# A change to a kernel

A Trainium2 kernel in Tile for eight cores. Each change is traced through the code before it is run; then its result is given, and at the end why.

## The inputs

From the reference program:

~~~python
D_MODEL = 1024
BATCH = 1
SEQ = 2048
DEPTH = 1
CHUNK = 64
N_META = 16
HEAD_DIM = 64
N_Q_HEADS = 16
N_KV_HEADS = 2
Q_PER_KV = N_Q_HEADS // N_KV_HEADS
ATTN_WIDTH = N_Q_HEADS * HEAD_DIM
KV_WIDTH = N_KV_HEADS * HEAD_DIM
WINDOW = 128
WINDOW_CHUNKS = WINDOW // CHUNK
ROT_DIM = HEAD_DIM // 4
ROPE_THETA = 500000.0
POOL_WINDOWS = (2, 4, 8, 16)
N_POOL_GROUPS = len(POOL_WINDOWS)
POOL_WIDTH = D_MODEL
POOL_GROUP_DIM = POOL_WIDTH // N_POOL_GROUPS
MIX_WIDTH = ATTN_WIDTH + POOL_WIDTH
SPLIT_SIZES = (ATTN_WIDTH, KV_WIDTH, KV_WIDTH, ATTN_WIDTH, POOL_WIDTH, POOL_WIDTH)
IN_WIDTH = sum(SPLIT_SIZES)
SPLIT_POINTS = tuple(int(s) for s in np.cumsum(SPLIT_SIZES)[:-1])
EPS = 1e-6
NEG_INF = -1e30
kernel_name = "hymba_swa_sink_pool_hybrid"
_drawn_inputs = setup_float32
def setup_float32(seed: int = 0) -> dict:
    key = jax.random.key(0)
    ks = jax.random.split(key, 9)
    f32 = jnp.float32
    x = jax.random.normal(ks[0], (BATCH, SEQ, D_MODEL), f32)
    meta_tokens = jax.random.normal(ks[1], (N_META, D_MODEL), f32)
    norm_gain = 1.0 + 0.02 * jax.random.normal(ks[2], (DEPTH, D_MODEL), f32)
    w_in = jax.random.normal(ks[3], (DEPTH, D_MODEL, IN_WIDTH), f32) * (D_MODEL ** -0.5)
    attn_sinks = jax.random.normal(ks[4], (DEPTH, N_Q_HEADS), f32)
    w_pool = jax.random.normal(ks[5], (DEPTH, N_POOL_GROUPS, POOL_GROUP_DIM, POOL_GROUP_DIM), f32) * (POOL_GROUP_DIM ** -0.5)
    pool_scale = 1.0 + 0.1 * jax.random.normal(ks[6], (DEPTH, POOL_WIDTH), f32)
    w_out = jax.random.normal(ks[7], (DEPTH, MIX_WIDTH, D_MODEL), f32) * (MIX_WIDTH ** -0.5)
    final_norm_gain = 1.0 + 0.02 * jax.random.normal(ks[8], (D_MODEL,), f32)
    return {"x": x, "meta_tokens": meta_tokens, "norm_gain": norm_gain, "w_in": w_in,
            "attn_sinks": attn_sinks, "w_pool": w_pool, "pool_scale": pool_scale,
            "w_out": w_out, "final_norm_gain": final_norm_gain}
def setup_float32(seed=0):
    import zlib
    import numpy as np
    out = dict(_drawn_inputs(seed))
    spreads = {}
    factors = {'meta_tokens': 2.77, 'norm_gain': 5.472, 'attn_sinks': 8.0, 'final_norm_gain': 2.996}
    for name, (base, spread) in spreads.items():
        noise = np.random.default_rng([zlib.crc32(name.encode()), seed]).standard_normal(out[name].shape)
        drawn = base * np.exp(spread * noise) if base else spread * noise
        out[name] = jnp.asarray(drawn.astype(out[name].dtype))
    for name, factor in factors.items():
        out[name] = (out[name] * factor).astype(out[name].dtype)
    return out
def setup_inputs():
    return {k: jnp.asarray(v).astype(jnp.bfloat16) for k, v in setup_float32(0).items()}
~~~

## The kernel

This version passes the check below.

~~~python
import numpy as np
import ml_dtypes
from concourse import mybir, bass
from concourse.libnrt import PhysicalAddress
import concourse.libnrt as libnrt
BF = mybir.dt.bfloat16
F32 = mybir.dt.float32
ALU = mybir.AluOpType
ACTF = mybir.ActivationFunctionType
AX = mybir.AxisListType
E = mybir.EngineType
EPS = 1e-6
NC_ = 352
KH, KQ, KM = 0, 64, 320
ZH, ZQ, ZM, ZN = 0, 64, 320, 384
NS = 128
def input_shard_spec():
    return {}
def core_table():
    half = 8
    inv = 500000.0 ** (-np.arange(half, dtype=np.float64) * (2.0 / 16))
    tab = np.zeros((8, 128, 2 * NC_ + 128), np.float32)
    perm = np.zeros((128, 128))
    for p in range(128):
        d = p % 64
        q = p + 8 if d < 8 else (p - 8 if d < 16 else p)
        perm[q, p] = 1.0
    tab[:, :, 2 * NC_:] = perm
    stab = np.zeros((8, 128, NS + 2), np.float32)
    for r in range(8):
        pos = np.zeros(NC_)
        pos[KQ:KM] = 16 + 256 * r + np.arange(256)
        pos[KH:KQ] = (16 + 256 * r - 64 + np.arange(64)) if r else np.arange(64) % 16
        pos[KM:KM + 16] = np.arange(16)
        ang = pos[None, :] * inv[:, None]
        C = np.ones((128, NC_))
        S = np.zeros((128, NC_))
        for kv in range(2):
            b = kv * 64
            C[b:b + 8] = np.cos(ang)
            C[b + 8:b + 16] = np.cos(ang)
            S[b:b + 8] = -np.sin(ang)
            S[b + 8:b + 16] = np.sin(ang)
        tab[r, :, 0:NC_] = C
        tab[r, :, NC_:2 * NC_] = S
        sel = np.zeros((128, NS))
        for j in range(64):
            sel[j if r else 64 + j % 16, j] = 1.0
        for j in range(16):
            for w in range(2):
                sel[64 + j, 64 + 32 * w + j] = 1.0
        stab[r, :, 0:NS] = sel
        stab[r, :, NS + 1] = 1.0
        if r == 0:
            stab[r, 0:64, NS] = -1e30
            stab[r, 0:64, NS + 1] = -3.0
    return tab.astype(ml_dtypes.bfloat16), stab.astype(ml_dtypes.bfloat16)
CW = {}
def const_table():
    parts = []
    off = 0
    def add(name, arr):
        nonlocal off
        CW[name] = (off, arr.shape[1])
        off += arr.shape[1]
        parts.append(arr)
    p = np.arange(128)
    selm = np.zeros((128, 32))
    selm[:, 0:16] = 1.0
    add("selm", selm)
    mask8 = np.zeros((128, 8, 64))
    for pp in range(128):
        mask8[pp, pp % 8, :] = 1.0
    add("mask8", mask8.reshape(128, 512))
    for n in (64, 32):
        add(f"fold{n}", (p[:, None] % n == p[None, :n]).astype(np.float32))
    return np.concatenate(parts, axis=1).astype(ml_dtypes.bfloat16)
def target_of(arm, r0=0):
    return PhysicalAddress.from_phys(
        libnrt.logical_to_physical_core_id(arm.logical - arm.logical % 8 + r0, arm.node_id_4), node_id=arm.node_id_4
    )
def arrivals(arm):
    tot = 0
    for r in range(1, 8):
        a = target_of(arm, r)
        tot += bin(libnrt.get_dma_mask_from_physical(a.phys, arm.pa.phys)).count("1")
    return tot
def kernel(tc, ins, outs):
    nc = tc.nc
    out = outs[0]
    ctab = const_table()
    ptab, stab = core_table()
    cdram = nc.inline_tensor(ctab, name="const_tab")
    sdram = nc.inline_tensor(stab, name="sel_tab")
    pdram = nc.inline_tensor(ptab, name="core_tab")
    from contextlib import ExitStack
    with ExitStack() as st:
        sb = st.enter_context(tc.sbuf_pool(name="sb", bufs=1))
        wk = st.enter_context(tc.sbuf_pool(name="wk", bufs=2))
        psum = st.enter_context(tc.psum_pool(name="psum", bufs=4))
        psuml = st.enter_context(tc.psum_pool(name="psuml", bufs=4))
        def T(shape, dt, name, tag=None):
            return sb.tile(shape, dt, name=name, tag=tag) if tag else sb.tile(shape, dt, name=name)
        def PS(name, shape=(128, 512), dt=F32):
            return psum.tile(list(shape), dt, name=name, tag="ps")
        def PL(name, shape=(128, 512), dt=F32):
            return psuml.tile(list(shape), dt, name=name, tag="pl")
        st.enter_context(tc.manual_schedule(engines={E.PE, E.DVE, E.Activation, E.Pool}))
        x = ins["x"]
        win, wout, wpool = ins["w_in"], ins["w_out"], ins["w_pool"]
        pid = nc.sync.partition_id()
        xt = [T([128, 1024], BF, "xt0"), T([128, 1024], BF, "xt1"), T([128, 1024], BF, "xt2")]
        NCA = 0
        cst = T([128, ctab.shape[1]], BF, "cst")
        ident = T([128, 128], BF, "ident")
        ones = T([128, 128], BF, "ones")
        nc.vector.memset(ones[:], 1.0)
        pt = T([128, ptab.shape[2]], BF, "pt")
        st_ = T([128, stab.shape[2]], BF, "st_")
        def C(name):
            o, n = CW[name]
            return cst[:, o:o + n]
        def wcols(t, o, name, c0, n, eng=None, k0=0, k1=8):
            (eng or nc.sync).dma_start(out=t[:, k0:k1, o:o + n], in_=win[0, 128 * k0:128 * k1, c0:c0 + n].rearrange("(k p) n -> p k n", p=128))
        def wslab(name, c0, n):
            t = T([128, 8, n], BF, name, tag=name + "_")
            wcols(t, 0, name, c0, n)
            return t
        wq = [T([128, 8, 512], BF, f"wq{i}", tag=f"wq{i}_") for i in range(2)]
        wcols(wq[0], 0, "wq0", 0, 256, nc.scalar, 0, 5)
        nc.sync.dma_start(out=xt[0][:], in_=x[0, bass.ds(pid * 256, 128), :])
        gna = T([8, 128], BF, "gna")
        gps = T([8, 128], BF, "gps")
        nc.gpsimd.dma_start(out=gna[:], in_=ins["norm_gain"][0, :].rearrange("(k p) -> k p", p=128))
        nc.gpsimd.affine_select(out=ident[:], in_=ones[:], pattern=[[-1, 128]], compare_op=ALU.is_equal, fill=0.0, base=0, channel_multiplier=1)
        ident = ident[:]
        nc.sync.dma_start(out=xt[1][:], in_=x[0, bass.ds(pid * 256 + 128, 128), :])
        wcols(wq[0], 0, "wq0", 0, 256, None, 5, 8)
        nc.gpsimd.dma_start(out=xt[2][64:80, :], in_=ins["meta_tokens"][:, :])
        nc.sync.dma_start(out=st_[:], in_=sdram[bass.ds(pid, 1), :, :].rearrange("o p f -> (o p) f"))
        nc.sync.dma_start(out=xt[2][0:64, :], in_=x[0, bass.ds((pid * 256 + 1984) % 2048, 64), :])
        nc.gpsimd.dma_start(out=gps[:], in_=ins["pool_scale"][0, :].rearrange("(k p) -> k p", p=128))
        wkv = wslab("wkv", 1024, 256)
        wcols(wq[0], 256, "wq0", 256, 256)
        nc.sync.dma_start(out=pt[:], in_=pdram[bass.ds(pid, 1), :, :].rearrange("o p f -> (o p) f"))
        wcols(wq[1], 0, "wq1", 512, 512)
        sk = T([128, 16], BF, "sk")
        nc.sync.dma_start(out=sk[:], in_=ins["attn_sinks"][0, :].partition_broadcast(128))
        wu = [wslab("wu0", 2304, 512), wslab("wu1", 2816, 512)]
        nc.sync.dma_start(out=cst[:, NCA:], in_=cdram[:, NCA:])
        wg = [wslab("wg0", 1280, 512), wslab("wg1", 1792, 512)]
        wgp = [wslab("wgp0", 3328, 512), wslab("wgp1", 3840, 512)]
        wp = T([128, 4, 2, 256], BF, "wp")
        nc.sync.dma_start(out=wp[:], in_=wpool[0].rearrange("g (k p) d -> p g k d", p=128))
        woa = T([128, 8, 1024], BF, "woa")
        wor = wout[0]
        nc.sync.dma_start(out=woa[:], in_=wor[0:1024, :].rearrange("(k p) n -> p k n", p=128))
        wop = [T([128, 4, 1024], BF, "wop0"), T([128, 4, 1024], BF, "wop1")]
        for hh in range(2):
            nc.sync.dma_start(out=wop[hh][:], in_=wor[1024 + 512 * hh:1536 + 512 * hh, :].rearrange("(k p) n -> p k n", p=128))
        PIECES = [(0, 64), (64, 32), (96, 32), (128, 32), (160, 32), (192, 32), (224, 32)]
        xs, fgs = [], {}
        for i, (r0, n) in enumerate(PIECES):
            w = 1024 * n // 128
            xs.append(T([128, w], BF, f"xs{i}"))
            for g in range(128 // n):
                nc.sync.dma_start(out=xs[i][n * g:n * g + n, :], in_=x[0, bass.ds(pid * 256 + r0, n), w * g:w * g + w])
        for n in (64, 32):
            w = 1024 * n // 128
            fgs[n] = T([128, w], BF, f"fgs{n}")
            for g in range(128 // n):
                nc.sync.dma_start(out=fgs[n][n * g:n * g + n, :], in_=ins["final_norm_gain"][w * g:w * g + w].partition_broadcast(n))
        wz = T([128, 512], BF, "wz")
        nc.vector.memset(wz[:], 0.0)
        pwarm = PS("pwarm")
        def warm(n):
            for _ in range(n):
                nc.tensor.matmul(pwarm[:], wz[:, 0:128], wz[:], start=True, stop=True)
        warm(7)
        epst = T([128, 1], F32, "epst")
        nc.vector.memset(epst[:], EPS)
        mhalf = T([128, 1], F32, "mhalf")
        nc.vector.memset(mhalf[:], -0.5)
        zT = T([128, 8, ZN], BF, "zT", tag="zg")
        zN = T([128, 8, 272], BF, "zN")
        ss = T([128, 4], F32, "ss")
        sb2 = T([128, 4], F32, "sb2")
        rs = T([128, 4], F32, "rs")
        rsv = T([128, 4], F32, "rsv")
        nc.gpsimd.memset(rsv[:], 0.0)
        junk = T([128, 512], BF, "junk")
        junkv = T([128, 512], BF, "junkv")
        gains = T([128, 16], F32, "gains")
        selw = st_[0:80, 0:NS]
        def stats(t):
            n = 80 if t == 2 else 128
            nc.scalar.activation(junk[0:n, 0:512], xt[t][0:n, 0:512], ACTF.Square, scale=1.0 / 32, accum_out=ss[0:n, t:t + 1])
            nc.vector.scalar_tensor_tensor(junkv[0:n, 0:512], xt[t][0:n, 512:1024], 1.0 / 1024, xt[t][0:n, 512:1024], ALU.mult, ALU.mult, accum_out=sb2[0:n, t:t + 1])
        def rms(t):
            n = 80 if t == 2 else 128
            nc.vector.scalar_tensor_tensor(ss[0:n, t:t + 1], ss[0:n, t:t + 1], EPS, sb2[0:n, t:t + 1], ALU.add, ALU.add)
            nc.gpsimd.tensor_tensor(rs[0:n, t:t + 1], ss[0:n, t:t + 1], mhalf[0:n, :], ALU.pow)
        dhl = {}
        def diag(t):
            n = 80 if t == 2 else 128
            base = selw if t == 2 else ident
            dh = T([128, 128], BF, f"dh{t}")
            dl = T([128, 128], BF, f"dl{t}")
            nc.vector.tensor_scalar(dh[0:n, :], base, rs[0:n, t:t + 1], None, ALU.mult)
            nc.vector.scalar_tensor_tensor(dl[0:n, :], base, rs[0:n, t:t + 1], dh[0:n, :], ALU.mult, ALU.subtract)
            dhl[t] = (dh, dl)
        def flip(t):
            pf = PL if t else PS
            banks = [pf("pza", (128, 5, 128), BF) if t < 2 else pf("pza", (128, 4, 128)), pf("pzb", (128, 4, 128), BF if t < 2 else F32)]
            ka = 5 if t < 2 else 4
            for k in range(8):
                o = banks[0][:, k, :] if k < ka else banks[1][:, k - ka, :]
                xk = xt[t][0:80 if t == 2 else 128, k * 128:k * 128 + 128]
                if t == 2:
                    nc.tensor.matmul(o, xk, selw, start=True, stop=True)
                else:
                    nc.tensor.transpose(o, xk, ident)
            return banks, ka
        def dest(t, k0, k1):
            if t == 2:
                return zT[:, k0:k1, :].rearrange("p k (b c) -> p k b c", c=64)[:, :, 0:6:5, :]
            return zT[:, k0:k1, ZQ + t * 128:ZQ + t * 128 + 128]
        def evac(t, f):
            banks, ka = f
            ga = gains[:, 0:ka].unsqueeze(2)
            src = banks[0][:]
            if t == 2:
                ga = ga.unsqueeze(3).to_broadcast([128, ka, 2, 64])
                src = src.rearrange("p k (b c) -> p k b c", c=64)
            else:
                ga = ga.to_broadcast([128, ka, 128])
            nc.vector.tensor_tensor(dest(t, 0, ka), src, ga, ALU.mult)
            for k in range(ka, 8):
                src = banks[1][:, k - ka, :]
                if t == 2:
                    src = src.rearrange("p (b c) -> p b c", c=64)
                nc.scalar.mul(dest(t, k, k + 1).squeeze(1), src, gains[:, k:k + 1])
        stats(0)
        g16 = PL("g16", (128, 8), BF)
        nc.tensor.transpose(g16[:, 0:8], gna[:], ident[0:8, 0:8])
        nc.vector.tensor_copy(gains[:, 0:8], g16[:, 0:8])
        f0 = flip(0)
        evac(0, f0)
        rms(0)
        f1 = flip(1)
        evac(1, f1)
        stats(1)
        rms(1)
        diag(0)
        qT = T([128, 8, 256], BF, "qT")
        qst = {}
        def proj_q(ip, mid=None):
            pq = (PL if ip == 1 else PS)("pq", (128, 2, 256))
            for s in range(2):
                if s and mid:
                    mid()
                m = 2 * ip + s
                for k in range(8):
                    nc.tensor.matmul(pq[:, s, :], wq[m // 4][:, k, (m % 4) * 128:(m % 4) * 128 + 128], zT[:, k, ZQ:ZM], start=k == 0, stop=k == 7)
            qst[ip] = pq
        pq = PS("pq", (128, 2, 256))
        for c0 in (0, 128):
            for m in range(2):
                for k in range(8):
                    nc.tensor.matmul(pq[:, m, c0:c0 + 128], wq[0][:, k, m * 128:m * 128 + 128], zT[:, k, ZQ + c0:ZQ + c0 + 128], start=k == 0, stop=k == 7)
        qst[0] = pq
        f2 = flip(2)
        stats(2)
        evac(2, f2)
        rms(2)
        diag(1)
        diag(2)
        Ct, St = pt[:, 0:NC_], pt[:, NC_:2 * NC_]
        V = T([128, 5, 128], BF, "V")
        VC = T([128, 128], BF, "VC")
        pv = PS("pv", (128, 3, 128))
        def v_window(w):
            for k in range(8):
                nc.tensor.matmul(pv[:, w, :], zT[:, k, 128 * w:128 * w + 128], wkv[:, k, 128:256], start=k == 0, stop=k == 7)
        pk = PS("pk", (128, NC_))
        def k_cols(c0, n):
            for k in range(8):
                nc.tensor.matmul(pk[:, c0:c0 + n], wkv[:, k, 0:128], zT[:, k, c0:c0 + n], start=k == 0, stop=k == 7)
        v_window(1)
        k_cols(KQ, 256)
        proj_q(1)
        pR = PL("pR", (128, ZN))
        R = T([128, ZN], F32, "R")
        for t in (0, 1):
            for i, d in enumerate(dhl[t]):
                nc.tensor.matmul(pR[:, ZQ + 128 * t:ZQ + 128 * t + 128], ones, d[:], start=i == 0, stop=i == 1)
        for c0, z0 in ((0, ZH), (64, ZM)):
            for i, d in enumerate(dhl[2]):
                nc.tensor.matmul(pR[:, z0:z0 + 64], ones[0:80, :], d[0:80, c0:c0 + 64], start=i == 0, stop=i == 1)
        nc.scalar.copy(R[:], pR[:])
        v_window(0)
        v_window(2)
        for c0, n in ((KH, 64), (KM, 32)):
            k_cols(c0, n)
        kraw = T([128, NC_], BF, "kraw")
        nc.gpsimd.tensor_copy(rsv[0:64, 0:1], rs[0:64, 2:3])
        nc.gpsimd.tensor_copy(rsv[64:128, 0:1], rs[0:64, 0:1])
        nc.gpsimd.tensor_copy(rsv[0:64, 1:2], rs[64:128, 0:1])
        nc.gpsimd.tensor_copy(rsv[64:128, 1:2], rs[0:64, 1:2])
        nc.gpsimd.tensor_copy(rsv[0:64, 2:3], rs[64:128, 1:2])
        nc.gpsimd.tensor_copy(rsv[64:80, 2:3], rs[64:80, 2:3])
        nc.gpsimd.tensor_copy(rsv[96:112, 2:3], rs[64:80, 2:3])
        for w, dst in ((0, V[:, 0, :]), (1, V[:, 2, :]), (2, VC[:])):
            nc.scalar.mul(dst, pv[:, w, :], rsv[:, w:w + 1])
        def z_norm(kk):
            nc.gpsimd.tensor_tensor(zN[:, kk:kk + 2, :], zT[:, kk:kk + 2, ZQ - 16:ZM], R[:, ZQ - 16:ZM].unsqueeze(1).to_broadcast([128, 2, 272]), ALU.mult)
        kt1 = T([128, NC_], BF, "kt1")
        def k_raw():
            nc.vector.tensor_tensor(kraw[:], pk[:], R[:, 0:NC_], ALU.mult)
            nc.gpsimd.tensor_tensor(kt1[:], kraw[:], Ct, ALU.mult)
        def v_shift():
            nc.scalar.copy(V[0:64, 1, :], V[64:128, 0, :])
            nc.scalar.copy(V[64:128, 1, :], V[0:64, 2, :])
            nc.scalar.copy(V[0:64, 3, :], V[64:128, 2, :])
            nc.scalar.copy(V[64:128, 3, :], VC[0:64, :])
            nc.scalar.copy(V[64:128, 4, :], VC[64:128, :])
            nc.scalar.copy(V[0:64, 4, :], VC[64:128, :])
        kd = T([128, 2, NC_], BF, "kd")
        def rot_k():
            pk2 = PL("pk2", (128, NC_))
            nc.tensor.matmul(pk2[:], pt[:, 2 * NC_:], kraw[:], start=True, stop=True)
            kt2 = T([128, NC_], BF, "kt2")
            nc.vector.tensor_tensor(kt2[:], pk2[:], St, ALU.mult)
            for kv in range(2):
                b = 64 * kv
                nc.vector.tensor_tensor(kd[b:b + 64, kv, :], kt1[b:b + 64, :], kt2[b:b + 64, :], ALU.add)
            nc.scalar.copy(kd[64:128, 0, :], kd[0:64, 0, :])
            nc.scalar.copy(kd[0:64, 1, :], kd[64:128, 1, :])
        nM = T([128, 4, 32], BF, "nM")
        nc.gpsimd.memset(nM[:], 0.0)
        skn = T([128, 2, 2, 2, 4], F32, "skn")
        for hp in range(2):
            for cp in range(2):
                nc.gpsimd.tensor_scalar(skn[:, :, hp, cp, :], sk[:, hp::2].rearrange("p (a b) -> p a b", a=2), -1.0, None, ALU.mult)
        Cq = Ct[:, KQ:KM].unsqueeze(1).to_broadcast([128, 2, 256])
        Sq = St[:, KQ:KM].unsqueeze(1).to_broadcast([128, 2, 256])
        def raw_q(ip):
            pq = qst[ip]
            qraw = wk.tile([128, 2, 256], BF, name="qraw")
            nc.vector.tensor_tensor(qraw[:], pq[:], R[:, ZQ:ZM].unsqueeze(1).to_broadcast([128, 2, 256]), ALU.mult)
            qst[ip] = qraw
        def cos_q(ip):
            qraw = qst[ip]
            q1 = wk.tile([128, 2, 544], BF, name="q1", tag="f0")[:, :, 0:256]
            (nc.vector if ip < 2 else nc.gpsimd).tensor_tensor(q1, qraw[:], Cq, ALU.mult)
            qst[ip] = (qraw, q1)
        def perm_q(ip):
            pq2 = (PS if ip == 3 else PL)("pq2", (128, 2, 256))
            qraw = qst[ip][0] if type(qst[ip]) is tuple else qst[ip]
            nc.tensor.matmul(pq2[:], pt[:, 2 * NC_:], qraw[:], start=True, stop=True)
            qp[ip] = pq2
        def rot_q(ip):
            q2 = wk.tile([128, 2, 544], BF, name="q2", tag="f1")[:, :, 0:256]
            nc.vector.tensor_tensor(q2, qp[ip][:], Sq, ALU.mult)
            nc.vector.tensor_tensor(qT[:, 2 * ip:2 * ip + 2, :], qst[ip][1], q2, ALU.add)
        def perm_rot_q(ip):
            perm_q(ip)
            rot_q(ip)
        qp = {}
        z_norm(0)
        k_raw()
        raw_q(0)
        cos_q(0)
        raw_q(1)
        cos_q(1)
        def mid2():
            rot_k()
            perm_rot_q(0)
        proj_q(2, mid=mid2)
        z_norm(2)
        z_norm(4)
        z_norm(6)
        perm_q(1)
        raw_q(2)
        rot_q(1)
        cos_q(2)
        v_shift()
        proj_q(3)
        perm_q(2)
        raw_q(3)
        rot_q(2)
        cos_q(3)
        pooled = T([128, 8, 256], BF, "pooled")
        def u_group(g, mid=None):
            u = wk.tile([128, 2, 272], BF, name="u")
            for s in range(2):
                m = 2 * g + s
                pu = PS("pu", (128, 272))
                for k in range(8):
                    nc.tensor.matmul(pu[:], wu[m // 4][:, k, (m % 4) * 128:(m % 4) * 128 + 128], zN[:, k, :], start=k == 0, stop=k == 7)
                if g == 0:
                    nc.scalar.copy(u[:, s, :], pu[:])
                else:
                    nc.vector.tensor_copy(u[:, s, :], pu[:])
                if s == 0 and mid:
                    mid()
            po = pooled[:, 2 * g:2 * g + 2, :]
            if g == 0:
                nc.gpsimd.tensor_tensor(po, u[:, :, 15:271], u[:, :, 16:272], ALU.subtract)
                return
            cur, lo = u, 0
            for lev in range(g + 1):
                sh = 1 << lev
                nxt = wk.tile([128, 2, 272], F32, name=f"w{lev}", tag=f"f{lev % 2}")
                lo2 = lo + sh
                nc.gpsimd.tensor_tensor(nxt[:, :, lo2:272], cur[:, :, lo2:272], cur[:, :, lo2 - sh:272 - sh], ALU.add)
                cur, lo = nxt, lo2
            def finish():
                nc.vector.scalar_tensor_tensor(po, u[:, :, 16:272], -float(2 << g), cur[:, :, 16:272], ALU.mult, ALU.add)
            return finish
        mask8 = C("mask8").rearrange("p (a b) -> p a b", a=8)
        HS = [128, 2, 2, 2, 4]
        Mm, Mt, MS, nb, Lw, Lm, es = [T(HS, F32, n) for n in ("Mm", "Mt", "MS", "nb", "Lw", "Lm", "es")]
        dm = T([128, 2, 2, 8, 16], F32, "dm")
        je = T([128, 128], BF, "je")
        def meta_max(kv):
            psm = [PS("psm", (128, 2, 4, 16)) for _ in range(2)]
            for mm in range(4):
                for cp in range(2):
                    for par in range(2):
                        c = 2 * cp + par
                        for hp in range(2):
                            b = 64 * hp
                            nc.tensor.matmul(psm[hp][64 * par:64 * par + 64, cp, mm, :], qT[b:b + 64, 4 * kv + mm, 64 * c:64 * c + 64], kd[b:b + 64, kv, KM:KM + 16], start=True, stop=True)
            for hp in range(2):
                if kv == 0:
                    nc.scalar.copy(dm[:, kv, hp], psm[hp][:].rearrange("p a b c -> p (a b) c"))
                else:
                    nc.vector.tensor_copy(dm[:, kv, hp], psm[hp][:].rearrange("p a b c -> p (a b) c"))
                nc.vector.tensor_reduce(Mt[:, kv, hp], dm[:, kv, hp], AX.X, ALU.max)
            nc.vector.scalar_tensor_tensor(MS[:, kv], Mt[:, kv], -0.125, skn[:, kv], ALU.mult, ALU.min)
        def row_scores(kv, cp):
            ps_ = [PL("psr", (128, 4, 128)) for _ in range(2)]
            for mm in range(4):
                m = kv * 4 + mm
                for par in range(2):
                    c = 2 * cp + par
                    for hp in range(2):
                        b = 64 * hp
                        nc.tensor.matmul(ps_[hp][64 * par:64 * par + 64, mm, :], qT[b:b + 64, m, 64 * c:64 * c + 64], kd[b:b + 64, kv, KH + 64 * c:KH + 64 * c + 128], start=True, stop=True)
            for hp in range(2):
                nc.vector.tensor_reduce(Mm[:, kv, hp, cp], ps_[hp][:], AX.X, ALU.max)
                nc.vector.scalar_tensor_tensor(nb[:, kv, hp, cp], Mm[:, kv, hp, cp], -0.125, MS[:, kv, hp, cp], ALU.mult, ALU.min)
            def row_exp():
                for hp in range(2):
                    for mm in range(4):
                        nc.scalar.activation(je[:], ps_[hp][:, mm, :], ACTF.Exp, bias=nb[:, kv, hp, cp, mm:mm + 1], scale=0.125, accum_out=Lw[:, kv, hp, cp, mm:mm + 1])
            return row_exp
        def meta_d(kv):
            for hp in range(2):
                nc.vector.scalar_tensor_tensor(dm[:, kv, hp], dm[:, kv, hp], 0.125, nb[:, kv, hp].rearrange("p a b -> p (a b)").unsqueeze(2).to_broadcast([128, 8, 16]), ALU.mult, ALU.add)
        u_group(0)
        meta_max(0)
        row_scores(0, 0)()
        row_scores(0, 1)()
        u1 = u_group(1, mid=lambda: perm_rot_q(3))
        meta_d(0)
        u2 = u_group(2)
        meta_max(1)
        row_scores(1, 0)()
        u1()
        u3 = u_group(3)
        last_rows = row_scores(1, 1)
        meta_d(1)
        g16b = PS("g16b", (128, 8), BF)
        nc.tensor.transpose(g16b[:], gps[:], ident[0:8, 0:8])
        for g in range(4):
            nc.vector.tensor_scalar(gains[:, 8 + 2 * g:10 + 2 * g], g16b[:, 2 * g:2 * g + 2], 0.5 / (2 << g), None, ALU.mult)
        biasm = T([128, 1], F32, "biasm")
        nc.vector.tensor_copy(biasm[:], st_[:, NS:NS + 1])
        cm = T([128, 1], F32, "cm")
        nc.vector.tensor_copy(cm[:], st_[:, NS + 1:NS + 2])
        nc.scalar.activation(dm[:], dm[:], ACTF.Exp)
        nc.vector.tensor_tensor(es[:], nb[:], skn[:], ALU.subtract)
        nc.scalar.activation(es[:], es[:], ACTF.Exp)
        last_rows()
        nc.vector.tensor_reduce(Lm[:].rearrange("p a b c d -> p (a b c d)"), dm[:].rearrange("p a b c d -> p (a b c) d"), AX.X, ALU.add)
        c0 = [t[:].rearrange("p a b c d -> p (a b) c d")[:, :, 0, :] for t in (Lw, Lm)]
        c1 = [t[:].rearrange("p a b c d -> p (a b) c d")[:, :, 1, :] for t in (Lw, Lm)]
        nc.vector.scalar_tensor_tensor(c0[0], c0[1], cm[:], c0[0], ALU.mult, ALU.add)
        nc.vector.tensor_tensor(c1[0], c1[1], c1[0], ALU.add)
        nc.vector.tensor_tensor(Lw[:], Lw[:], es[:], ALU.add)
        nc.scalar.activation(Lw[:], Lw[:], ACTF.Ln, scale=2.0)
        nc.vector.tensor_tensor(nb[:], nb[:], Lw[:], ALU.subtract)
        for kv in range(2):
            nbj = nb[:, kv].rearrange("p a b c -> p (a b) c")
            nc.vector.tensor_scalar(nM[:, :, 4 * kv:4 * kv + 4], nbj, 8.0, None, ALU.mult)
            nc.vector.scalar_tensor_tensor(nM[:, :, 8 + 4 * kv:12 + 4 * kv], nbj, 8.0, nM[:, :, 4 * kv:4 * kv + 4], ALU.mult, ALU.subtract)
        gate = T([128, 16, 256], BF, "gate")
        last_th = [None]
        def gate_pair(m0):
            pg = PS("pg", (128, 2, 256))
            for s in range(2):
                m = m0 + s
                w = (wg if m < 8 else wgp)[(m % 8) // 4]
                for k in range(8):
                    nc.tensor.matmul(pg[:, s, :], w[:, k, (m % 4) * 128:(m % 4) * 128 + 128], zN[:, k, 16:272], start=k == 0, stop=k == 7)
            th = wk.tile([128, 2, 256], BF, name="th", tag="th")
            last_th[0] = th
            nc.scalar.activation(th[:], pg[:], ACTF.Tanh, scale=0.5)
            nc.vector.scalar_tensor_tensor(gate[:, m0:m0 + 2, :], th[:], 1.0, pg[:], ALU.add, ALU.mult)
        gate_pair(0)
        gate_pair(2)
        gate_pair(4)
        gate_pair(6)
        pnm = PL("pnm", (128, 128), BF)
        nc.tensor.transpose(pnm[:], nM[:].rearrange("p a b -> p (a b)"), ident)
        bd = [T([128, 8, 64], BF, f"bd{par}") for par in range(2)]
        for par in range(2):
            nc.vector.tensor_tensor(bd[par][:], pnm[:, par * 64:par * 64 + 64].unsqueeze(1).to_broadcast([128, 8, 64]), mask8, ALU.mult)
        PT = T([128, 4, 2, 8, 64], BF, "PT")
        PTm = T([128, 2, 8, 64], BF, "PTm")
        selm = C("selm")
        def key_scores(par):
            pst = {}
            for cp in range(2):
                for kv in range(2):
                    for hp in range(2):
                        c = 2 * cp + par
                        b = 64 * hp
                        if kv == 0:
                            pst[cp, hp] = PL("pst", (128, 8, 64))
                        nc.tensor.matmul(pst[cp, hp][:, 4 * kv:4 * kv + 4, :], kd[b:b + 64, kv, KH + 64 * c:KH + 64 * c + 128], qT[b:b + 64, 4 * kv:4 * kv + 4, 64 * c:64 * c + 64], start=kv == 0, stop=False, skip_group_check=True)
            for cp in range(2):
                for hp in range(2):
                    j = 2 * hp + cp
                    nc.tensor.matmul(pst[cp, hp][:], ones[32 * j:32 * j + 32, :], bd[par][32 * j:32 * j + 32, :, :], start=False, stop=True, skip_group_check=True)
            for cp in range(2):
                for hp in range(2):
                    c = 2 * cp + par
                    bias = biasm[:] if c == 0 else 0.0
                    nc.scalar.activation(PT[:, c, hp, :, :], pst[cp, hp][:], ACTF.Exp, bias=bias, scale=0.125)
        def meta_scores():
            pstm = [PL("pstm", (128, 8, 64)) for _ in range(2)]
            for kv in range(2):
                for c in range(4):
                    for hp in range(2):
                        b = 64 * hp
                        nc.tensor.matmul(pstm[hp][32 * c:32 * c + 32, 4 * kv:4 * kv + 4, :], kd[b:b + 64, kv, KM:KM + 32], qT[b:b + 64, 4 * kv:4 * kv + 4, 64 * c:64 * c + 64], start=kv == 0, stop=False, skip_group_check=True)
            for c in range(4):
                for hp in range(2):
                    j = 2 * hp + c // 2
                    nc.tensor.matmul(pstm[hp][32 * c:32 * c + 32, :, :], selm[32 * j:32 * j + 32, :], bd[c % 2][32 * j:32 * j + 32, :, :], start=False, stop=True, skip_group_check=True)
            for hp in range(2):
                nc.scalar.activation(PTm[:, hp, :, :], pstm[hp][:], ACTF.Exp, scale=0.125)
        gate_pair(8)
        key_scores(0)
        u2()
        gate_pair(10)
        key_scores(1)
        u3()
        meta_scores()
        gate_pair(12)
        gated = T([128, 16, 256], BF, "gated", tag="zg")
        def values(cs):
            po = {c: PL("po", (128, 8, 64)) for c in cs}
            for c in cs:
                for kv in range(2):
                    for hp in range(2):
                        nc.tensor.matmul(po[c][64 * hp:64 * hp + 64, 4 * kv:4 * kv + 4, :], V[:, c, 64 * kv:64 * kv + 64], PT[:, c, hp, 4 * kv:4 * kv + 4, :], start=kv == 0, stop=False, skip_group_check=True)
            for kv in range(2):
                for hp in range(2):
                    for c in cs:
                        nc.tensor.matmul(po[c][64 * hp:64 * hp + 64, 4 * kv:4 * kv + 4, :], V[32 * c:32 * c + 32, 4, 64 * kv:64 * kv + 64], PTm[32 * c:32 * c + 32, hp, 4 * kv:4 * kv + 4, :], start=False, stop=kv == 1, skip_group_check=True)
            for c in cs:
                nc.vector.tensor_tensor(gated[:, 0:8, 64 * c:64 * c + 64], po[c][:], gate[:, 0:8, 64 * c:64 * c + 64], ALU.mult)
        def pool_mix(g):
            pm = PS("pm", (128, 2, 256))
            for dh in range(2):
                for k in range(2):
                    nc.tensor.matmul(pm[:, dh, :], wp[:, g, k, dh * 128:dh * 128 + 128], pooled[:, 2 * g + k, :], start=k == 0, stop=k == 1)
            for dh in range(2):
                m = 2 * g + dh
                if g < 2:
                    ms = wk.tile([128, 2, 272], F32, name="ms", tag=f"f{dh}")[:, 0, 0:256]
                    nc.scalar.mul(ms, pm[:, dh, :], gains[:, 8 + m:9 + m])
                    nc.gpsimd.tensor_tensor(gated[:, 8 + m, :], ms, gate[:, 8 + m, :], ALU.mult)
                    continue
                nc.vector.scalar_tensor_tensor(gated[:, 8 + m, :], pm[:, dh, :], gains[:, 8 + m:9 + m], gate[:, 8 + m, :], ALU.mult, ALU.mult)
        values((0, 1))
        pool_mix(0)
        pool_mix(1)
        gate_pair(14)
        values((2, 3))
        pool_mix(2)
        pool_mix(3)
        sqd = T([128, 1], F32, "sqd")
        nc.scalar.activation(sqd[:], last_th[0][:, 0, 0:1], ACTF.Sqrt, bias=epst[:], scale=0.0)
        def wo(k):
            return woa[:, k, :] if k < 8 else wop[(k - 8) // 4][:, (k - 8) % 4, :]
        fold = {}
        for n in (64, 32):
            fold[n] = T([128, n], F32, f"fold{n}")
            nc.vector.tensor_copy(fold[n][:], C(f"fold{n}"))
        lnd = [T([128, 8, 512], BF, "land0", tag="wq0_")[:]]
        for tag in ("wq1_", "wu0_", "wu1_"):
            lp = T([128, 2, 8, 256], BF, "landp_" + tag, tag=tag)
            lnd += [lp[:, 0], lp[:, 1]]
        def post_a(i, pp):
            r0, n = PIECES[i]
            w = 8 * n
            hi = wk.tile([128, w], F32, name=f"hi{n}")
            si = wk.tile([128, 1], F32, name="si")
            if i == len(PIECES) - 1:
                hi = pp
            else:
                nc.vector.tensor_tensor(hi[:], pp[:], xs[i][:], ALU.add)
            nc.scalar.activation(junkv[:, 0:w], hi[:], ACTF.Square, scale=1.0 / 32, accum_out=si[:])
            if i == len(PIECES) - 1:
                nc.vector.tensor_tensor(hf[:], pp[:], fgs[n][:], ALU.mult)
            return hi, si
        def post_b(i, hi, si):
            n = PIECES[i][1]
            psi = PS("psi", (128, 1))
            for g in range(128 // n):
                nc.tensor.matmul(psi[n * g:n * g + n, :], fold[n][:, 0:n], si[:], start=True, stop=True)
            rj = wk.tile([128, 1], F32, name="rj")
            ri = wk.tile([128, 1], F32, name="ri")
            nc.scalar.activation(ri[:], psi[:], ACTF.Sqrt, bias=epst[:])
            nc.vector.reciprocal(rj[:], ri[:])
            if i == len(PIECES) - 1:
                nc.vector.tensor_scalar(lnd[i][:, 0, :], hf[:], rj[:], None, ALU.mult)
            else:
                nc.vector.scalar_tensor_tensor(lnd[i][:, 0, :], hi[:], rj[:], fgs[n][:], ALU.mult, ALU.mult)
        hf = T([128, 256], F32, "hf")
        prev = None
        for i, (r0, n) in enumerate(PIECES):
            w = 8 * n
            pp = PS("pp", (128, w))
            last = i == len(PIECES) - 1
            if last:
                for g in range(128 // n):
                    nc.tensor.matmul(pp[n * g:n * g + n, :], ident[:, r0 - 128:r0 - 128 + n], xt[1][:, g * w:g * w + w], start=True, stop=False, skip_group_check=True)
            for k in range(16):
                if prev and k == 12:
                    post_b(*prev)
                for g in range(128 // n):
                    nc.tensor.matmul(pp[n * g:n * g + n, :], gated[:, k, r0:r0 + n], wo(k)[:, g * w:g * w + w], start=k == 0 and not last, stop=k == 15, skip_group_check=True)
            prev = (i,) + post_a(i, pp)
        post_b(*prev)
        out8 = out[0].rearrange("(s r) c -> r s c", s=8)
        allnd = [l[:, 1:8, :] for l in lnd]
        with tc.collective(replica_groups=[list(range(8))], shared_outs=allnd, sems=len(PIECES)) as cc:
            for i, (r0, n) in enumerate(PIECES):
                w = 8 * n
                for arm in tc.SwitchCoreId([E.Pool, E.SP], n=128):
                    r = arm.logical % 8
                    if r == 0:
                        if i == 0:
                            cc.wait_entry_barrier(synchronizes=allnd)
                        cc.wait_inc(cc.sems[i], arrivals(arm), acquire=[allnd[i]])
                        for g in range(128 // n):
                            (nc.sync if g < 2 else nc.gpsimd).dma_start(out=out8[r0:r0 + n, :, w * g:w * g + w], in_=lnd[i][n * g:n * g + n, :, :])
                    else:
                        tgt = target_of(arm)
                        cc.remote_dma(
                            lnd[i][:, r, :], lnd[i][:, 0, :], remote_sem=cc.sems[i], pid=tgt.pnc, routing_id=tgt.rid,
                            dma_engine_mask=libnrt.get_dma_mask_from_physical(arm.pa.phys, tgt.phys),
                        )
~~~

## The check

Each version is built for the chip and then run in the instruction-level simulator with its race detector on. The run must end, and the outputs must be finite and agree with the reference within bounds. A version can fail by a data race, a semaphore race, a deadlock, NaN or inf, wrong values, a read of memory that it has not written, or a refusal by the build. The simulator fills memory that was never written with NaN and refuses most reads of bytes that still belong to an earlier tile. Tile gives a tile its slot at its first write; tiles of one tag take their slots in the order in which the code first writes them, while other ready work may be reordered; a deadlock over slots is found when the kernel is built. The race detector takes semaphore waits and drains, with what follows from them, as order. Queue order serves between TensorE's matmuls and transposes, except in the row-tile case below; on another engine it does not order a compute instruction's write after an earlier compute instruction's read, whatever the distance. It also counts as data races, when nothing orders them, two engines on one PSUM bank and 32-partition quadrant, reads included; two matmuls from different row tiles of one tiling mode into one bank and quadrant; and two Pool instructions in which different Q7 cores both read or both write the same 16 partitions, the cores being counted from each operand's start partition. A wait on an engine's compute instruction covers its earlier compute instructions. Most reads of SBUF or PSUM bytes last written under another tensor's name are refused, padding included.

## Change 1, to the kernel above

~~~diff
--- before.py
+++ after.py
@@ -342,6 +342,10 @@
         for hp in range(2):
             for cp in range(2):
                 nc.gpsimd.tensor_scalar(skn[:, :, hp, cp, :], sk[:, hp::2].rearrange("p (a b) -> p a b", a=2), -1.0, None, ALU.mult)
+        biasm = T([128, 1], F32, "biasm")
+        nc.gpsimd.tensor_copy(biasm[:], st_[:, NS:NS + 1])
+        cm = T([128, 1], F32, "cm")
+        nc.gpsimd.tensor_copy(cm[:], st_[:, NS + 1:NS + 2])
         Cq = Ct[:, KQ:KM].unsqueeze(1).to_broadcast([128, 2, 256])
         Sq = St[:, KQ:KM].unsqueeze(1).to_broadcast([128, 2, 256])
         def raw_q(ip):
@@ -363,9 +367,6 @@
             q2 = wk.tile([128, 2, 544], BF, name="q2", tag="f1")[:, :, 0:256]
             nc.vector.tensor_tensor(q2, qp[ip][:], Sq, ALU.mult)
             nc.vector.tensor_tensor(qT[:, 2 * ip:2 * ip + 2, :], qst[ip][1], q2, ALU.add)
-        def perm_rot_q(ip):
-            perm_q(ip)
-            rot_q(ip)
         qp = {}
         z_norm(0)
         k_raw()
@@ -375,35 +376,38 @@
         cos_q(1)
         def mid2():
             rot_k()
-            perm_rot_q(0)
+            perm_q(0)
         proj_q(2, mid=mid2)
         z_norm(2)
         z_norm(4)
         z_norm(6)
         perm_q(1)
         raw_q(2)
+        rot_q(0)
         rot_q(1)
         cos_q(2)
         v_shift()
         proj_q(3)
         perm_q(2)
         raw_q(3)
-        rot_q(2)
         cos_q(3)
         pooled = T([128, 8, 256], BF, "pooled")
-        def u_group(g, mid=None):
-            u = wk.tile([128, 2, 272], BF, name="u")
-            for s in range(2):
-                m = 2 * g + s
-                pu = PS("pu", (128, 272))
-                for k in range(8):
-                    nc.tensor.matmul(pu[:], wu[m // 4][:, k, (m % 4) * 128:(m % 4) * 128 + 128], zN[:, k, :], start=k == 0, stop=k == 7)
-                if g == 0:
-                    nc.scalar.copy(u[:, s, :], pu[:])
-                else:
-                    nc.vector.tensor_copy(u[:, s, :], pu[:])
-                if s == 0 and mid:
-                    mid()
+        us = {}
+        u_tiles = st.enter_context(tc.sbuf_pool(name="up", bufs=4))
+        def u_half(g, s):
+            if s == 0:
+                us[g] = u_tiles.tile([128, 2, 272], BF, name="u")
+            u = us[g]
+            m = 2 * g + s
+            pu = PS("pu", (128, 272))
+            for k in range(8):
+                nc.tensor.matmul(pu[:], wu[m // 4][:, k, (m % 4) * 128:(m % 4) * 128 + 128], zN[:, k, :], start=k == 0, stop=k == 7)
+            if m == 0:
+                nc.scalar.copy(u[:, s, :], pu[:])
+            else:
+                nc.vector.tensor_copy(u[:, s, :], pu[:])
+        def u_pool(g):
+            u = us[g]
             po = pooled[:, 2 * g:2 * g + 2, :]
             if g == 0:
                 nc.gpsimd.tensor_tensor(po, u[:, :, 15:271], u[:, :, 16:272], ALU.subtract)
@@ -418,6 +422,22 @@
             def finish():
                 nc.vector.scalar_tensor_tensor(po, u[:, :, 16:272], -float(2 << g), cur[:, :, 16:272], ALU.mult, ALU.add)
             return finish
+        gate = T([128, 16, 256], BF, "gate")
+        last_th = [None]
+        th_pool = st.enter_context(tc.sbuf_pool(name="thp", bufs=3))
+        def gate_pair(m0):
+            pg = PS("pg", (128, 2, 256))
+            for s in range(2):
+                m = m0 + s
+                w = (wg if m < 8 else wgp)[(m % 8) // 4]
+                for k in range(8):
+                    nc.tensor.matmul(pg[:, s, :], w[:, k, (m % 4) * 128:(m % 4) * 128 + 128], zN[:, k, 16:272], start=k == 0, stop=k == 7)
+            th = th_pool.tile([128, 2, 256], BF, name="th", tag="th")
+            last_th[0] = th
+            nc.scalar.activation(th[:], pg[:], ACTF.Tanh, scale=0.5)
+            def gate_out():
+                nc.vector.scalar_tensor_tensor(gate[:, m0:m0 + 2, :], th[:], 1.0, pg[:], ALU.add, ALU.mult)
+            return gate_out
         mask8 = C("mask8").rearrange("p (a b) -> p a b", a=8)
         HS = [128, 2, 2, 2, 4]
         Mm, Mt, MS, nb, Lw, Lm, es = [T(HS, F32, n) for n in ("Mm", "Mt", "MS", "nb", "Lw", "Lm", "es")]
@@ -459,29 +479,33 @@
         def meta_d(kv):
             for hp in range(2):
                 nc.vector.scalar_tensor_tensor(dm[:, kv, hp], dm[:, kv, hp], 0.125, nb[:, kv, hp].rearrange("p a b -> p (a b)").unsqueeze(2).to_broadcast([128, 8, 16]), ALU.mult, ALU.add)
-        u_group(0)
+        u_half(0, 0)
         meta_max(0)
         row_scores(0, 0)()
         row_scores(0, 1)()
-        u1 = u_group(1, mid=lambda: perm_rot_q(3))
+        u_half(0, 1)
+        u_pool(0)
+        rot_q(2)
+        u_half(1, 0)
+        perm_q(3)
+        rot_q(3)
+        u_half(1, 1)
         meta_d(0)
-        u2 = u_group(2)
+        u1 = u_pool(1)
+        u_half(2, 0)
+        u_half(2, 1)
         meta_max(1)
         row_scores(1, 0)()
-        u1()
-        u3 = u_group(3)
+        u2 = u_pool(2)
+        u_half(3, 0)
+        u_half(3, 1)
         last_rows = row_scores(1, 1)
         meta_d(1)
-        g16b = PS("g16b", (128, 8), BF)
-        nc.tensor.transpose(g16b[:], gps[:], ident[0:8, 0:8])
-        for g in range(4):
-            nc.vector.tensor_scalar(gains[:, 8 + 2 * g:10 + 2 * g], g16b[:, 2 * g:2 * g + 2], 0.5 / (2 << g), None, ALU.mult)
-        biasm = T([128, 1], F32, "biasm")
-        nc.vector.tensor_copy(biasm[:], st_[:, NS:NS + 1])
-        cm = T([128, 1], F32, "cm")
-        nc.vector.tensor_copy(cm[:], st_[:, NS + 1:NS + 2])
+        nc.vector.tensor_tensor(es[:], nb[:], skn[:], ALU.subtract)
+        u1()
+        u3 = u_pool(3)
+        gate_pair(0)()
         nc.scalar.activation(dm[:], dm[:], ACTF.Exp)
-        nc.vector.tensor_tensor(es[:], nb[:], skn[:], ALU.subtract)
         nc.scalar.activation(es[:], es[:], ACTF.Exp)
         last_rows()
         nc.vector.tensor_reduce(Lm[:].rearrange("p a b c d -> p (a b c d)"), dm[:].rearrange("p a b c d -> p (a b c) d"), AX.X, ALU.add)
@@ -496,28 +520,14 @@
             nbj = nb[:, kv].rearrange("p a b c -> p (a b) c")
             nc.vector.tensor_scalar(nM[:, :, 4 * kv:4 * kv + 4], nbj, 8.0, None, ALU.mult)
             nc.vector.scalar_tensor_tensor(nM[:, :, 8 + 4 * kv:12 + 4 * kv], nbj, 8.0, nM[:, :, 4 * kv:4 * kv + 4], ALU.mult, ALU.subtract)
-        gate = T([128, 16, 256], BF, "gate")
-        last_th = [None]
-        def gate_pair(m0):
-            pg = PS("pg", (128, 2, 256))
-            for s in range(2):
-                m = m0 + s
-                w = (wg if m < 8 else wgp)[(m % 8) // 4]
-                for k in range(8):
-                    nc.tensor.matmul(pg[:, s, :], w[:, k, (m % 4) * 128:(m % 4) * 128 + 128], zN[:, k, 16:272], start=k == 0, stop=k == 7)
-            th = wk.tile([128, 2, 256], BF, name="th", tag="th")
-            last_th[0] = th
-            nc.scalar.activation(th[:], pg[:], ACTF.Tanh, scale=0.5)
-            nc.vector.scalar_tensor_tensor(gate[:, m0:m0 + 2, :], th[:], 1.0, pg[:], ALU.add, ALU.mult)
-        gate_pair(0)
-        gate_pair(2)
-        gate_pair(4)
-        gate_pair(6)
+        late = [gate_pair(m) for m in (2, 4, 6)]
         pnm = PL("pnm", (128, 128), BF)
         nc.tensor.transpose(pnm[:], nM[:].rearrange("p a b -> p (a b)"), ident)
         bd = [T([128, 8, 64], BF, f"bd{par}") for par in range(2)]
         for par in range(2):
             nc.vector.tensor_tensor(bd[par][:], pnm[:, par * 64:par * 64 + 64].unsqueeze(1).to_broadcast([128, 8, 64]), mask8, ALU.mult)
+        for f in late:
+            f()
         PT = T([128, 4, 2, 8, 64], BF, "PT")
         PTm = T([128, 2, 8, 64], BF, "PTm")
         selm = C("selm")
@@ -553,14 +563,18 @@
                     nc.tensor.matmul(pstm[hp][32 * c:32 * c + 32, :, :], selm[32 * j:32 * j + 32, :], bd[c % 2][32 * j:32 * j + 32, :, :], start=False, stop=True, skip_group_check=True)
             for hp in range(2):
                 nc.scalar.activation(PTm[:, hp, :, :], pstm[hp][:], ACTF.Exp, scale=0.125)
-        gate_pair(8)
+        gate_pair(8)()
         key_scores(0)
         u2()
-        gate_pair(10)
+        gate_pair(10)()
         key_scores(1)
         u3()
+        g16b = PS("g16b", (128, 8), BF)
+        nc.tensor.transpose(g16b[:], gps[:], ident[0:8, 0:8])
+        for g in range(4):
+            nc.vector.tensor_scalar(gains[:, 8 + 2 * g:10 + 2 * g], g16b[:, 2 * g:2 * g + 2], 0.5 / (2 << g), None, ALU.mult)
         meta_scores()
-        gate_pair(12)
+        gate_pair(12)()
         gated = T([128, 16, 256], BF, "gated", tag="zg")
         def values(cs):
             po = {c: PL("po", (128, 8, 64)) for c in cs}
@@ -590,7 +604,7 @@
         values((0, 1))
         pool_mix(0)
         pool_mix(1)
-        gate_pair(14)
+        gate_pair(14)()
         values((2, 3))
         pool_mix(2)
         pool_mix(3)
~~~

### Trace

1. Hunks in order.
- `biasm` and `cm` move up to after `skn` and change from `nc.vector` to `nc.gpsimd`; source is `st_`, bf16 to F32, [128, 1].
- `perm_rot_q` goes.
- `mid2` keeps only `perm_q(0)` of `perm_rot_q(0)`; `rot_q(0)` follows `raw_q(2)`; `rot_q(2)` leaves its place after `raw_q(3)`.
- `u_group` splits into `u_half` and `u_pool`; `u` moves to pool `up`, 4 buffers; half m = 1 is evacuated by DVE.
- `gate_pair` moves up, takes `th` from `thp` (3 buffers), and returns its DVE product as a closure.
- The middle is reordered: `rot_q(2)` after `row_scores(0, 1)`, `u1()` after `u_pool(2)`, `es` subtract earlier, `gate_pair(0)()` earlier, `g16b` out.
- Gates 2, 4 and 6 are traced before `pnm`, their products after `bd`.
- `g16b` with its four scalings lands after `u3()`. Other gates are called in place.

2. `biasm` and `cm`: are the operands legal for Pool? Both sides are SBUF, so the PSUM ban does not apply. `st_` is filled on all 128 partitions by the `sdram` DMA, column NS + 1 included. Source and destination start at partition 0, so each Q7 core keeps to its own partitions, and the neighbours `skn` and `z_norm` also start there. The readers are the `key_scores` activation (`bias = biasm[:] if c == 0`) and the DVE step with `cm[:]`, both later in code and ordered by Tile's semaphores.

3. Names. `perm_rot_q` was called in `mid2` and in the lambda of `u_group(1, ...)`; both are gone. `gate`, `last_th`, `us` and `u_tiles` are defined before use. Each closure holds its own `th`, `pg`, `m0`, `u`, `cur`, `po`. `u_pool(0)` returns None, and nobody calls it.

4. Rotation tiles, tag f0 (2 slots). `cos_q(0)` and `cos_q(1)` fill both. `cos_q(2)` on Pool needs q1(0) or q1(1) released; `rot_q(0)` and `rot_q(1)` precede it in code and run on DVE. `cos_q(3)` takes the other. Then `w0` of `u_pool(1)` needs q1(2) or q1(3) released, and `rot_q(2)`, `rot_q(3)` both stand before it.
Tag f1: q2(0), q2(1), q2(2), q2(3) are each consumed by the add that directly follows. No wait points backwards.
`qraw` has two slots: `raw_q(2)` needs `cos_q(0)` and `perm_q(0)`, both earlier. `raw_q(3)` needs `cos_q(1)` and `perm_q(1)`, both earlier.

5. Does any score read an unrotated qT? `meta_max(0)` and `row_scores(0, ...)` read `4 * kv + mm` = 0..3, written by `rot_q(0)` and `rot_q(1)`. `meta_max(1)` reads 4..7; `rot_q(2)` and `rot_q(3)` stand before `u_half(1, 1)`, well ahead. kd is complete after `rot_k`.

6. PSUM tag "pl" (4 banks), the delicate place. `pq2` of ip = 2 is written by `perm_q(2)` but read by `rot_q(2)`, which now follows `row_scores(0, 0)()` and `row_scores(0, 1)()`. Those want two "psr" banks each, four in all, with one bank held. Can PE stall for ever?
Before them, `pk2`, `pq2(0)` and `pq2(1)` have readers earlier in DVE's order, so three banks come free. `row_scores(0, 0)` takes two, and the first psr of `row_scores(0, 1)` takes the third. The second psr finds no bank free. The slot allocator draws from a free pool, so any release serves: the first pair of psr is released after its reduce on DVE and its eight Exps on ACT. Those Exps need `nb`, whose DVE steps need only `MS` (`meta_max(0)`) and the same banks. None waits for a PE instruction behind the stalled one. The stall ends.
A strict rotation that insisted on `pq2(2)`'s bank would be different: DVE meets the second reduce before `rot_q(2)`, and that would be a cycle. The allocator's free-pool description speaks against it, but this is the weakest point.

7. PSUM tag "ps" (4 banks). `pq2(3)` is read by `rot_q(3)` right after it. `pu` tiles are copied at once, `psm` banks by ACT or DVE within `meta_max`. pg(0) is released by `gate_pair(0)()`. pg(2), pg(4) and pg(6) are held together: three of four, while PE next does `pnm` in "pl". Their products come after `bd` on DVE, which needs `pnm` and thus the `nM` chain; that chain needs ACT's Ln, which precedes these Tanhs on ACT. Closed by `for f in late: f()` standing before `gate_pair(8)()`.
`pnm` finds psr(1, 0) released and psr(1, 1) released by `last_rows()`. `key_scores(0)` then takes four banks once `bd` has read `pnm`.

8. `thp`: th(0) is released by its product; th(2), th(4), th(6) fill three slots. th(8) comes after the three late products. Nothing else is pending.

9. Pool trees. f0/f1 first writes: g = 1: w0, w1; g = 2: w0, w1, w2; g = 3: w0, w1, w2, w3.
- g = 1 leaves w1 in f1 live until `u1()`, now after `u_pool(2)`. g = 2 needs one f1 slot for w1: the other is free. Its w0 and w2 in f0 fit, w0 of g = 1 being dead.
- g = 3: w0 uses the f0 slot of the dead g = 2 w0; w1 uses f1 after `u1()` or after g = 2's w1 dies; w2 needs an f0 slot, and g = 3's w0 dies once w1 has read it. Even were it to wait for `u2()`, that is a DVE step after `key_scores(0)` depending on no later Pool step.
- w3 follows likewise.
`u1()` on DVE waits for g = 1's tree, which needs only u(1). No cycle. `u` tiles: four for four groups, so no reuse at all.

10. `es` moved ahead: all of `nb` must exist. `row_scores(1, 1)` writes `nb[:, 1, hp, 1]` when called, before the subtract; the other three quarters are earlier. The later `nb - Lw` comes after, in order. The Exps of `dm` and `es` follow `meta_d(1)` and the subtract.

11. `g16b` after `u3()`: `gps` and `ident` exist, and the output has eight bf16 columns, an even unit-step count, so each pair is an aligned word. `gains[:, 8:16]` is next read in `pool_mix(0)`, after `values((0, 1))`. It is written before its reader.

12. Space. `sb` tiles come to about 180.3 KB, `wk` was about 21.3 KB, near 201.6 KB together. The change removes u (2176) and th (2048) and adds 4352 and 3072, a net 3200 bytes, giving about 204.8 KB. The SBUF page of the Trainium skill leaves about 208 KiB, 212992 bytes. Some 8 KB remain.

13. Weighing. No data, value or legality fault remains: each moved read follows its writer in code, and Tile supplies the waits. The riskiest new placement is `rot_q(2)` behind `row_scores(0, 1)()`, with `pq2(2)` holding a bank; it is closed by `row_scores(0, 0)()` releasing its two psr banks through its own Exps. The forecast is a pass, with deadlock over "pl" as the residual risk.

Verdict before the run: it passes the check (chance of passing: 82 in 100).

### Result

The version passed the check.

## Why change 1 passed

A near version deadlocked:

~~~text
concourse.bass_interp.DeadlockException: Deadlock detected!
Tile u_782 (needed by I-792, InstTensorCopy from kernel.py::407) is waiting for a slot of tag 'u' (without tag= or offset=, a tile's tag is its name) of pool 'wk' (bufs=2); all of that tag's slots are held by u_654, u_686.
Tile pg_896 (needed by I-897, InstMatmult from kernel.py::433) is waiting for a slot of tag 'ps' of pool 'psum' (bufs=4); all of that tag's slots are held by pg_837, pg_877, pu_783, pu_793.
If the tiles on a line above must be live at the same time, raise bufs= for their tag or give some of them another tag.
[cut]
~~~

From that version to this one:

~~~diff
--- before.py
+++ after.py
@@ -394,7 +394,8 @@
         pooled = T([128, 8, 256], BF, "pooled")
         us = {}
+        u_tiles = st.enter_context(tc.sbuf_pool(name="up", bufs=4))
         def u_half(g, s):
             if s == 0:
-                us[g] = wk.tile([128, 2, 272], BF, name="u")
+                us[g] = u_tiles.tile([128, 2, 272], BF, name="u")
             u = us[g]
             m = 2 * g + s
~~~

The easiest place to break was the life of `u`. `finish()` reads both the tree result and `u[:, :, 16:272]`, so u(1) and u(2) stay live until `u1()` and `u2()`. The change puts `u_half(3, 0)` and `u_half(3, 1)` before `u1()`, and `u2()` comes only after `key_scores(0)`. So u(1), u(2) and u(3) must be live together.

The near version kept `wk.tile` with 2 buffers. Its message has u_782, needed by an `InstTensorCopy`, waiting for a slot while u_654 and u_686 hold both. Counting tiles and instructions in code order makes u_782 u(3) and the holders u(1) and u(2). The copy and `u1()` are both DVE work, and `u1()` stands behind the copy in the code, so the release sits behind the wait. The ps line is likely the consequence: pu_783 and pu_793 are the uncopied halves, and two `pg` tiles wait for DVE products stuck further back.

Here `u_tiles` has `bufs=4` for four groups, so no `u` waits for a slot. The rule comes from the check's text and the message: a tile takes its slot at first write, and where all slots of its tag are held and their releases are all ordered behind that write, none of them can ever come.

In the passing kernel `u1()` stood before `u_group(3)`, so two slots sufficed.

On a chip. No chip run of this version is shown, and a pass in the simulator leaves that open.

The trace in hindsight. The forecast was right. Step 9 decided it: "`u` tiles: four for four groups, so no reuse at all"; it did not spell out that u(1), u(2) and u(3) overlap ahead of `u1()`.

Recounted: `u` is 1088 bytes and `th` 1024, so 4352 + 3072 − 2176 − 2048 = 3200; the single tiles add up to about 180.1 thousand bytes before padding, near step 12's figure.

Step 6 rested on the free-pool description for `pq2(2)` holding a "pl" bank past both `row_scores(0, ...)` calls. The pass settles that no slot cycle arises there.

To carry over. When, under a `manual_schedule` that lists the engine, a consumer closure such as `u1()` is moved behind later first writes of the same tag on the same engine, count the tiles of that tag live at once against `bufs`, and check that each release on that engine stands ahead of the write that needs it.
